# A change to a kernel

A Trainium2 kernel in Tile. Each change is traced through the code before it is run; then its result is given, and at the end why.

## The inputs

From the reference program:

~~~python
D_MODEL = 1024
BATCH = 1
SEQ = 1024
DEPTH = 1
SSD_EXPAND = 2
SSD_D_INNER = SSD_EXPAND * D_MODEL
SSD_HEAD_DIM = 64
SSD_N_HEADS = SSD_D_INNER // SSD_HEAD_DIM
SSD_N_GROUPS = 4
SSD_HEADS_PER_GROUP = SSD_N_HEADS // SSD_N_GROUPS
SSD_D_STATE = 128
SSD_CONV_WIDTH = 4
SSD_CHUNK = 128
SSD_CONV_DIM = SSD_D_INNER + 2 * SSD_N_GROUPS * SSD_D_STATE
DT_MIN = 1e-3
DT_MAX = 1e-1
SC_WIDTH = D_MODEL
SC_CONV_WIDTH = 3
N_BRANCHES = 2
D_FF = 2816
FFN_CONV_WIDTH = 3
EPS = 1e-6
IN_SPLIT_SIZES = (SSD_D_INNER, SSD_CONV_DIM, SSD_N_HEADS,
                  SC_WIDTH, SC_WIDTH, SC_WIDTH, N_BRANCHES * D_MODEL)
D_IN_PROJ = sum(IN_SPLIT_SIZES)
kernel_name = "hybrid_ssd_shortconv_adaln_block"
_drawn_inputs = setup_inputs
def setup_inputs(seed: int = 0) -> dict:
    key = jax.random.key(seed)
    ks = jax.random.split(key, 32)
    f32 = jnp.float32
    def dense(k, fan_in, fan_out, scale=1.0):
        return jax.random.normal(k, (DEPTH, fan_in, fan_out), f32) * (scale * fan_in ** -0.5)
    def gain(k, n):
        return 1.0 + 0.05 * jax.random.normal(k, (DEPTH, n), f32)
    def small(k, shape, s=0.02):
        return s * jax.random.normal(k, shape, f32)
    u = jax.random.uniform(ks[8], (DEPTH, SSD_N_HEADS), f32)
    dt0 = jnp.exp(u * (np.log(DT_MAX) - np.log(DT_MIN)) + np.log(DT_MIN))
    dt_bias = dt0 + jnp.log(-jnp.expm1(-dt0))
    a_log = jnp.log(jax.random.uniform(ks[9], (DEPTH, SSD_N_HEADS), f32, 1.0, 16.0))
    return {
        "x": jax.random.normal(ks[0], (BATCH, SEQ, D_MODEL), f32),
        "c": jax.random.normal(ks[1], (BATCH, D_MODEL), f32),
        "ada_w": dense(ks[2], D_MODEL, 6 * D_MODEL, 0.5),
        "ada_b": small(ks[3], (DEPTH, 6 * D_MODEL)),
        "mix_pre_g": gain(ks[4], D_MODEL),
        "mix_post_g": gain(ks[5], D_MODEL),
        "w_in": dense(ks[6], D_MODEL, D_IN_PROJ),
        "ssd_conv_w": jax.random.normal(ks[7], (DEPTH, SSD_CONV_WIDTH, SSD_CONV_DIM), f32) * SSD_CONV_WIDTH ** -0.5,
        "ssd_conv_b": small(ks[10], (DEPTH, SSD_CONV_DIM)),
        "ssd_dt_bias": dt_bias,
        "ssd_a_log": a_log,
        "ssd_d": 1.0 + 0.1 * jax.random.normal(ks[11], (DEPTH, SSD_N_HEADS), f32),
        "ssd_norm_g": gain(ks[12], SSD_D_INNER),
        "w_ssd_out": dense(ks[13], SSD_D_INNER, D_MODEL),
        "sc_conv_w": jax.random.normal(ks[14], (DEPTH, SC_CONV_WIDTH, SC_WIDTH), f32) * SC_CONV_WIDTH ** -0.5,
        "w_sc_out": dense(ks[15], SC_WIDTH, D_MODEL),
        "w_o": dense(ks[16], D_MODEL, D_MODEL),
        "ffn_pre_g": gain(ks[17], D_MODEL),
        "ffn_post_g": gain(ks[18], D_MODEL),
        "w_up": dense(ks[19], D_MODEL, 2 * D_FF),
        "ffn_conv_w": jax.random.normal(ks[20], (DEPTH, FFN_CONV_WIDTH, 2 * D_FF), f32) * FFN_CONV_WIDTH ** -0.5,
        "ffn_conv_b": small(ks[21], (DEPTH, 2 * D_FF)),
        "w_down": dense(ks[22], D_FF, D_MODEL),
    }
def setup_inputs(seed=0):
    import zlib
    import numpy as np
    out = dict(_drawn_inputs(seed))
    spreads = {}
    factors = {'mix_post_g': 3.4,
     'ssd_conv_b': 8.0,
     'ssd_d': 4.643,
     'ssd_norm_g': 6.223,
     'ffn_pre_g': 2.99,
     'ffn_post_g': 3.975,
     'ffn_conv_b': 7.261}
    for name, (base, spread) in spreads.items():
        noise = np.random.default_rng([zlib.crc32(name.encode()), seed]).standard_normal(out[name].shape)
        drawn = base * np.exp(spread * noise) if base else spread * noise
        out[name] = __import__('jax').numpy.asarray(drawn.astype(out[name].dtype))
    for name, factor in factors.items():
        out[name] = (out[name] * factor).astype(out[name].dtype)
    return out
~~~

## The kernel

This version passes the check below.

~~~python
from contextlib import ExitStack
import concourse.bass as bass
import concourse.tile as tile
from concourse import mybir
from concourse.masks import make_identity
from concourse._compat import with_exitstack
F32 = mybir.dt.float32
F32R = mybir.dt.float32r
BF16 = mybir.dt.bfloat16
AF = mybir.ActivationFunctionType
ALU = mybir.AluOpType
P = 128
T = 1024
D = 1024
KT = D // P
NG = 4
NCH = 8
DFF = 2816
KF = DFF // P
EPS = 1e-6
PACK = [
    ("c", 8), ("ada_b", 48), ("mix_pre_g", 8), ("ffn_pre_g", 8),
    ("mix_post_g", 8), ("ffn_post_g", 8), ("norm_g", 16),
    ("ssd_d", 16), ("ssd_w", 96), ("ssd_b", 24), ("sc_w", 24), ("ffn_w", 132),
    ("ffn_b", 44), ("dt_bias", 1), ("a_log", 1),
]
@with_exitstack
def hybrid_kernel(ctx: ExitStack, tc: tile.TileContext, x, pack, ada_w, w_in,
                  w_ssd, w_sc, w_o, w_up, w_down, out):
    nc = tc.nc
    V, S, G, PE, SY = nc.vector, nc.scalar, nc.gpsimd, nc.tensor, nc.sync
    const = ctx.enter_context(tc.tile_pool(name="const", bufs=1))
    rawp = ctx.enter_context(tc.tile_pool(name="rawp", bufs=4))
    ev = ctx.enter_context(tc.tile_pool(name="ev", bufs=4))
    qp = ctx.enter_context(tc.tile_pool(name="qp", bufs=10))
    act = ctx.enter_context(tc.tile_pool(name="act", bufs=36))
    small = ctx.enter_context(tc.tile_pool(name="small", bufs=4))
    dram = ctx.enter_context(tc.tile_pool(name="dram", bufs=1, space=bass.MemoryType.DRAM))
    class Scope:
        def __init__(self):
            self.es = ExitStack()
        def pool(self, name, bufs, **kw):
            return self.es.enter_context(tc.tile_pool(name=name, bufs=bufs, **kw))
        def psum(self, name, bufs):
            return self.pool(name, bufs, space=bass.MemoryType.PSUM)
        def close(self):
            self.es.close()
    cur = {}
    def evt(name):
        return ev.tile([P, T], F32, tag="ev", name=name)
    def qt(name):
        return qp.tile([P, 512], F32, tag="q", name=name)
    def bank(name):
        return cur["sp"].tile([P, 512], F32, tag="sp", name=name)
    npack = sum(n for _, n in PACK)
    pk = const.tile([P, npack], F32, name="pk")
    SY.dma_start(pk, pack)
    cv = {}
    off = 0
    for nm, n in PACK:
        cv[nm] = pk[:, off:off + n]
        off += n
    ident = const.tile([P, P], F32, name="ident")
    make_identity(nc, ident)
    ones = const.tile([P, P], F32, name="ones")
    G.memset(ones, 1.0)
    nhalf = const.tile([P, 1], F32, name="nhalf")
    G.memset(nhalf, -0.5)
    xbc_d = [dram.tile([P, 6, T], F32, name=f"xbc_d{g}") for g in range(NG)]
    z_d = [dram.tile([P, 4, T], F32, name=f"z_d{g}") for g in range(NG)]
    y_d = [dram.tile([P, 4, T], F32, name=f"y_d{g}") for g in range(NG)]
    ysc_d = [dram.tile([P, T], F32, name=f"ysc_d{i}") for i in range(KT)]
    gate_d = [dram.tile([P, T], F32, name=f"gate_d{i}") for i in range(16)]
    f_d = [dram.tile([P, T], F32, name=f"f_d{i}") for i in range(KF)]
    x1_d = [dram.tile([P, D], F32, name=f"x1_d{i}") for i in range(NCH)]
    g_d = [dram.tile([P, D], F32, name=f"g_d{i}") for i in range(2)]
    h2_d = [dram.tile([P, 512], F32, name=f"h2_d{k}") for k in range(KT)]
    a21_d = [dram.tile([P, 512], F32, name=f"a21_d{k}") for k in range(4)]
    acs_d = dram.tile([NCH, 32, P], F32, name="acs_d")
    def rstd_from(ss, n, name):
        m = small.tile([P, 1], F32, tag="ms", name=name + "_m")
        V.tensor_scalar(m, ss, 1.0 / n, EPS, op0=ALU.mult, op1=ALU.add)
        r = small.tile([P, 1], F32, tag="rstd", name=name)
        G.tensor_tensor(r, m, nhalf, op=ALU.pow)
        return r
    def load_raw(src, name):
        raw = rawp.tile([P, T], F32, tag="raw", name=name + "_raw")
        SY.dma_start(raw, src)
        return raw
    def split(src, hi, lo):
        S.copy(hi, src)
        V.tensor_sub(lo, src, hi.bitcast(F32))
    def load_split(src, name):
        raw = load_raw(src, name)
        hi = cur["wp"].tile([P, T], F32R, tag="hi", name=name + "_hi")
        lo = cur["wp"].tile([P, T], F32R, tag="lo", name=name + "_lo")
        split(raw, hi, lo)
        return [(hi[:, k * P:(k + 1) * P], lo[:, k * P:(k + 1) * P]) for k in range(8)]
    def small_split(src, name):
        hi = cur["ws"].tile([P, 512], F32R, tag="whi", name=name + "_hi")
        lo = cur["ws"].tile([P, 512], F32R, tag="wlo", name=name + "_lo")
        split(src, hi, lo)
        return [(hi[:, k * P:(k + 1) * P], lo[:, k * P:(k + 1) * P]) for k in range(4)]
    def gemm_into(ps, A, W):
        n = len(A)
        for k in range(n):
            wh, wl = W[k]
            for th in range(2):
                ah, al = A[k][th]
                PE.matmul(ps[th], wh, ah, start=(k == 0), stop=False)
                PE.matmul(ps[th], wh, al, start=False, stop=False)
            for th in range(2):
                PE.matmul(ps[th], wl, A[k][th][0], start=False, stop=(k == n - 1))
    def gemm(A, W, name):
        ps = cur["pm"].tile([P, 2, 512], F32, tag="mm", name=name)
        gemm_into([ps[:, 0, :], ps[:, 1, :]], A, W)
        return ps.rearrange("p a b -> p (a b)")
    def product(ps, A, W, first):
        for k in range(4):
            wh, wl = W[k]
            ah, al = A[k]
            skip = not first
            PE.matmul(ps, wh, ah, start=(first and k == 0), stop=False, skip_group_check=skip)
            PE.matmul(ps, wh, al, start=False, stop=False, skip_group_check=skip)
            PE.matmul(ps, wl, ah, start=False, stop=(k == 3), skip_group_check=skip)
    def pair(A, src0, src1, name):
        r0 = load_raw(src0, name + "_0")
        r1 = load_raw(src1, name + "_1")
        b11, b21, b12, b22 = r0[:, 0:512], r0[:, 512:T], r1[:, 0:512], r1[:, 512:T]
        w11 = small_split(b11, name + "_b11")
        w21 = small_split(b21, name + "_b21")
        def tt(n):
            return cur["ws"].tile([P, 512], F32, tag="t", name=f"{name}_{n}", bufs=3)
        t1 = tt("t1")
        V.tensor_sub(t1, b12, b11)
        w1 = small_split(t1, name + "_t1")
        t2 = tt("t2")
        V.tensor_sub(t2, b22, t1)
        w2 = small_split(t2, name + "_t2")
        w22 = small_split(b22, name + "_b22")
        t3 = tt("t3")
        V.tensor_sub(t3, b22, b12)
        w3 = small_split(t3, name + "_t3")
        t4 = tt("t4")
        V.tensor_sub(t4, b21, t2)
        w4 = small_split(t4, name + "_t4")
        p1 = bank(name + "_p1")
        p2 = bank(name + "_p2")
        p5 = bank(name + "_p5")
        u0 = evt(name + "_u0")
        u1 = evt(name + "_u1")
        product(p1, A["11"], w11, True)
        q1 = qt(name + "_q1")
        S.copy(q1, p1)
        product(p2, A["12"], w21, True)
        V.tensor_tensor(u0[:, 0:512], p2, q1, op=ALU.add)
        product(p5, A["s1"], w1, True)
        q5 = qt(name + "_q5")
        S.copy(q5, p5)
        product(p1, A["s2"], w2, False)
        q6 = qt(name + "_q6")
        S.copy(q6, p1)
        product(p5, A["s4"], w22, False)
        V.tensor_tensor(u1[:, 0:512], p5, q6, op=ALU.add)
        product(p1, A["s3"], w3, False)
        V.tensor_tensor(u1[:, 512:T], p1, q5, op=ALU.add)
        product(p1, A["22"], w4, False)
        S.copy(u0[:, 512:T], p1)
        return u0, u1
    def new_act(name, pool=None):
        if pool is None:
            return act.tile([P, 512], F32R, tag="act", name=name)
        return pool.tile([P, 512], F32R, tag="sx", name=name)
    def split_act(src, name, pool=None):
        d = (new_act(name + "h", pool), new_act(name + "l", pool))
        split(src, *d)
        return d
    csil = const.tile([P, 8], F32, name="csil")
    S.activation(csil, cv["c"], AF.Silu)
    def ada_chan(i, name):
        acc = [qt(f"{name}_acc{h}") for h in range(2)]
        for k in range(KT):
            pc = load_raw(ada_w[k * P:(k + 1) * P, i * D:(i + 1) * D], f"{name}_p{k}")
            for h in range(2):
                src = pc[:, h * 512:h * 512 + 512]
                if k == 0:
                    V.tensor_scalar(acc[h], src, csil[:, 0:1], None, op0=ALU.mult)
                else:
                    V.scalar_tensor_tensor(acc[h], src, csil[:, k:k + 1], acc[h], op0=ALU.mult, op1=ALU.add)
        ps = cur["ax"].tile([P, 512], F32, tag=cur["axt"], name=name + "_ps")
        for j in range(KT):
            PE.matmul(ps[:, j:j + 1], acc[j // 4][:, (j % 4) * P:(j % 4 + 1) * P], ones[:, 0:1], start=True, stop=True)
        r = const.tile([P, 8], F32, name=name + "_c")
        V.tensor_add(r, ps[:, 0:8], cv["ada_b"][:, i * 8:(i + 1) * 8])
        return r
    def plus_one(r, g):
        V.scalar_tensor_tensor(r, r, 1.0, cv[g], op0=ALU.add, op1=ALU.mult)
        return r
    def ada_gate(i, g, dst, name):
        r = ada_chan(i, name)
        V.tensor_mul(r, r, cv[g])
        for hf in range(2):
            d = qt(f"{name}_d{hf}")
            for j in range(4):
                V.tensor_scalar(d[:, j * P:(j + 1) * P], ident, r[:, hf * 4 + j:hf * 4 + j + 1], None, op0=ALU.mult)
            ps = bank(f"{name}_ps{hf}")
            PE.matmul(ps, ones, d, start=True, stop=True)
            e = qt(f"{name}_e{hf}")
            S.copy(e, ps)
            SY.dma_start(dst[:, hf * 512:hf * 512 + 512], e)
    junk = const.tile([P, D], BF16, name="junk")
    def sumsq(src, name):
        ss = small.tile([P, 1], F32, tag="ss", name=name)
        S.activation(junk, src, AF.Square, accum_out=ss)
        return ss
    def channels(tiles, th, s, b, name):
        for k in range(KT):
            ps = bank(f"{name}_t{th}_{k}")
            for j in range(4):
                PE.transpose(ps[:, j * P:(j + 1) * P], tiles[j][:, k * P:(k + 1) * P], ident)
            t = qt(f"{name}_a{th}_{k}")
            S.activation(t, ps, AF.Identity, scale=s[:, k:k + 1], bias=b[:, k:k + 1])
            yield t
    def build_lower(ts, A, name, plain=None):
        keep = {"21": [], "s1": []}
        for k, t in enumerate(ts):
            if k < 4:
                u = cur["sx"].tile([P, 512], F32, tag="sx", name=f"{name}_k21_{k}")
                G.tensor_copy(u, t)
                keep["21"].append(u)
                if plain is not None:
                    SY.dma_start(a21_d[k], t)
                    plain.append(split_act(t, f"{name}21_{k}", cur["sx"]))
            else:
                A["22"].append(split_act(t, f"{name}22_{k}"))
                u = cur["sx"].tile([P, 512], F32, tag="sx", name=f"{name}_ks1_{k}")
                G.tensor_tensor(u, t, keep["21"][k - 4], op=ALU.add)
                keep["s1"].append(u)
                A["s1"].append(split_act(u, f"{name}s1_{k}"))
        return keep
    def build_upper(ts, A, keep, name):
        for k, t in enumerate(ts):
            if k < 4:
                A["11"].append(split_act(t, f"{name}11_{k}"))
                s2t, s3t = keep["s1"][k], keep["21"][k]
                G.tensor_tensor(s2t, s2t, t, op=ALU.subtract)
                A["s2"].append(split_act(s2t, f"{name}s2_{k}", None if k < 2 else cur["sx"]))
                G.tensor_tensor(s3t, t, s3t, op=ALU.subtract)
                A["s3"].append(split_act(s3t, f"{name}s3_{k}", cur["sx"]))
            else:
                A["12"].append(split_act(t, f"{name}12_{k}"))
                G.tensor_tensor(t, t, keep["s1"][k - 4], op=ALU.subtract)
                A["s4"].append(split_act(t, f"{name}s4_{k}", cur["sx"]))
    def operands():
        return {n: [] for n in ("11", "12", "22", "s1", "s2", "s3", "s4")}
    def pair_scope():
        ph = Scope()
        cur["sx"] = ph.pool("sx", 20)
        cur["ws"] = ph.pool("ws", 7)
        cur["sp"] = ph.psum("b7", 7)
        cur["ax"], cur["axt"] = ph.psum("ax", 1), "ax"
        return ph
    ph = pair_scope()
    tokS = const.tile([P, NCH, 4, 32], F32, name="tokS")
    def load_x(th):
        xs = []
        for j in range(4):
            i = th * 4 + j
            xt = evt(f"x{i}")
            SY.dma_start(xt, x[i * P:(i + 1) * P, :])
            r = rstd_from(sumsq(xt, f"xss{i}"), D, f"xr{i}")
            V.tensor_scalar(xt, xt, r, None, op0=ALU.mult)
            xs.append(xt)
        return xs
    xs = load_x(1)
    s1 = plus_one(ada_chan(1, "sc1"), "mix_pre_g")
    sh1 = ada_chan(0, "sh1")
    A1 = operands()
    a21 = []
    keep = build_lower(channels(xs, 1, s1, sh1, "h"), A1, "h", a21)
    build_upper(channels(load_x(0), 0, s1, sh1, "h"), A1, keep, "h")
    def dt_gemm():
        raw = load_raw(w_in[0], "wdt")
        W = small_split(raw[:, 0:512], "wdt0") + small_split(raw[:, 512:T], "wdt1")
        pss = [bank("dtps0"), bank("dtps1")]
        Ap = [(A1["11"][k], a21[k]) for k in range(4)] + [(A1["12"][k], A1["22"][k]) for k in range(4)]
        gemm_into(pss, Ap, W)
        for th in range(2):
            S.activation(dtv[:, th * 512:th * 512 + 512], pss[th], AF.Identity, bias=cv["dt_bias"])
    def dt_phase():
        nega = const.tile([P, 1], F32, name="nega")
        S.activation(nega, cv["a_log"], AF.Exp)
        V.tensor_scalar(nega, nega, -1.0, None, op0=ALU.mult)
        for th in range(2):
            v = dtv[:, th * 512:th * 512 + 512]
            e = qt(f"dt_e{th}")
            V.scalar_tensor_tensor(e, v, -1.0, v, op0=ALU.mult, op1=ALU.min)
            S.activation(e, e, AF.Exp)
            u = qt(f"dt_u{th}")
            V.tensor_scalar(u, e, 1.0, None, op0=ALU.add)
            l = qt(f"dt_l{th}")
            S.activation(l, u, AF.Ln)
            V.tensor_scalar(v, v, 0.0, None, op0=ALU.max)
            V.tensor_add(v, v, l)
            V.scalar_tensor_tensor(e, u, -1.0, e, op0=ALU.add, op1=ALU.subtract)
            V.reciprocal(u, u)
            V.tensor_mul(e, e, u)
            V.tensor_sub(v, v, e)
            a = qt(f"dt_a{th}")
            V.tensor_scalar(a, v, nega, None, op0=ALU.mult)
            cs = qt(f"dt_cs{th}")
            for c in range(4):
                sl = slice(c * P, (c + 1) * P)
                V.tensor_tensor_scan(cs[:, sl], ones, a[:, sl], 0.0, op0=ALU.mult, op1=ALU.add)
            SY.dma_start(acs_d[th * 4:th * 4 + 4].rearrange("c h l -> h c l"),
                         cs[0:32, :].rearrange("h (c l) -> h c l", c=4))
            st = qt(f"dt_st{th}")
            S.copy(st[0:32, :], cs[0:32, :])
            V.tensor_copy(st[32:64, :], v[32:64, :])
            S.activation(st[64:96, :], cs[64:96, :], AF.Exp)
            for c in range(4):
                sl = slice(c * P, (c + 1) * P)
                S.activation(st[96:128, sl], cs[96:128, sl], AF.Exp, scale=-1.0,
                             bias=cs[96:128, c * P + P - 1:c * P + P])
            ps = bank(f"tokps{th}")
            for j in range(4):
                PE.transpose(ps[:, j * P:(j + 1) * P], st[:, j * P:(j + 1) * P], ident)
            V.tensor_copy(tokS[:, th * 4:th * 4 + 4], ps.rearrange("p (c q h) -> p c q h", c=4, q=4))
    dtv = evt("dtv")
    dt_gemm()
    def xbc_pair(g, j):
        us = pair(A1, w_in[1 + g * 10 + j], w_in[1 + g * 10 + j + 1], f"x{g}_{j}")
        for o in range(2):
            u = us[o]
            t = g * 6 + j + o
            w = cv["ssd_w"][:, t * 4:t * 4 + 4]
            v = evt(f"xv{t}")
            S.activation(v, u, AF.Identity, scale=w[:, 3:4], bias=cv["ssd_b"][:, t:t + 1])
            for k in (2, 1, 0):
                s = 3 - k
                V.scalar_tensor_tensor(v[:, s:], u[:, :T - s], w[:, k:k + 1], v[:, s:], op0=ALU.mult, op1=ALU.add)
            S.activation(v, v, AF.Silu)
            SY.dma_start(xbc_d[g][:, j + o, :], v)
    def z_pair(g, j):
        us = pair(A1, w_in[1 + g * 10 + 6 + j], w_in[1 + g * 10 + 7 + j], f"z{g}_{j}")
        for o in range(2):
            S.activation(us[o], us[o], AF.Silu)
            SY.dma_start(z_d[g][:, j + o, :], us[o])
    for g in range(NG):
        for j in range(0, 6, 2):
            xbc_pair(g, j)
        if g == 0:
            dt_phase()
        for j in range(0, 4, 2):
            z_pair(g, j)
    ph.close()
    wps = Scope()
    cur["wp"] = wps.pool("wp", 2)
    pss = Scope()
    cur["pm"] = pss.psum("pm", 2)
    cur["sp"] = pss.psum("sp", 4)
    cur["ax"], cur["axt"] = cur["sp"], "sp"
    for k in range(4):
        t = qt(f"a21r{k}")
        SY.dma_start(t, a21_d[k])
        a21[k] = split_act(t, f"a21b_{k}")
    A1p = [(A1["11"][k], a21[k]) for k in range(4)] + [(A1["12"][k], A1["22"][k]) for k in range(4)]
    ph = Scope()
    ld = ph.pool("ld", 2)
    sw = ph.pool("sw", 1)
    mask = sw.tile([P, P], F32, name="mask")
    G.memset(mask, 1.0)
    G.affine_select(out=mask, in_=mask, pattern=[[1, P]], base=0, channel_multiplier=-1,
                    compare_op=ALU.is_ge, fill=0.0)
    def bc(ap, n):
        return ap.unsqueeze(2).to_broadcast([P, ap.shape[1], n])
    pend = []
    def ssd_late():
        pn, y2, r, nm, yo, g, c = pend.pop(0)
        rs = sw.tile([P, P], F32, tag="rs", name=f"rs{nm}", bufs=2)
        V.tensor_scalar(rs, ident, r, None, op0=ALU.mult)
        tc.keep_in_program_order(PE.matmul(pn[:, 0:P], ones, rs, start=True, stop=True))
        V.tensor_tensor(y2, y2, pn[:, 0:P].unsqueeze(1).to_broadcast([P, 4, P]), op=ALU.mult)
        if c % 2 == 1:
            SY.dma_start(y_d[g][:, :, (c - 1) * P:(c + 1) * P], yo)
    def ssd_group(g):
        state = None
        xb = zt = yo = None
        for c in range(NCH):
            nm = f"{g}_{c}"
            if c % 2 == 0:
                tsl = slice(c * P, c * P + 256)
                xb = ld.tile([P, 6, 256], F32, tag="xb", name=f"xb{nm}")
                SY.dma_start(xb, xbc_d[g][:, :, tsl])
                zt = ld.tile([P, 4, 256], F32, tag="zt", name=f"zt{nm}")
                SY.dma_start(zt, z_d[g][:, :, tsl])
                yo = ld.tile([P, 4, 256], F32, tag="yo", name=f"yo{nm}")
            cs = slice((c % 2) * P, (c % 2) * P + P)
            hs = slice(g * 8, g * 8 + 8)
            E = ld.tile([P, 8, P], F32, tag="E", name=f"E{nm}")
            SY.dma_start(E.rearrange("p h l -> p (h l)"),
                         acs_d[c, hs, :].rearrange("h l -> (h l)").partition_broadcast(P))
            if c < NCH - 1 and c > 0:
                cd = small.tile([P, 8], F32, tag="cd", name=f"cd{nm}")
                S.activation(cd, E[:, :, P - 1], AF.Exp)
            tS = tokS[:, c]
            ps = bank(f"xT{nm}")
            for i in range(4):
                PE.transpose(ps[:, i * P:(i + 1) * P], xb[:, i, cs], ident)
            xdt = sw.tile([P, 8, 64], F32, tag="xdt", name=f"xdt{nm}", bufs=2)
            V.tensor_tensor(xdt, ps.rearrange("p (h d) -> p h d", h=8), bc(tS[:, 1, hs], 64), op=ALU.mult)
            pb = bank(f"BT{nm}")
            PE.matmul(pb[:, P:2 * P], xb[:, 4, cs], xb[:, 5, cs], start=True, stop=True)
            sm = sw.tile([P, P], F32, tag="sm", name=f"sm{nm}")
            V.tensor_tensor(sm, pb[:, P:2 * P], mask, op=ALU.mult)
            if c < NCH - 1:
                PE.transpose(pb[:, 0:P], xb[:, 4, cs], ident)
                Bt = sw.tile([P, P], F32, tag="Bt", name=f"Bt{nm}")
                S.copy(Bt, pb[:, 0:P])
                xw = sw.tile([P, 8, 64], F32, tag="xw", name=f"xw{nm}")
                G.tensor_tensor(xw, xdt, bc(tS[:, 3, hs], 64), op=ALU.mult)
            for h in range(8):
                V.tensor_scalar(E[:, h, :], E[:, h, :], tS[:, 0, g * 8 + h:g * 8 + h + 1], 0.0,
                                op0=ALU.subtract, op1=ALU.min)
            S.activation(E, E, AF.Exp)
            V.tensor_tensor(E, E, sm.unsqueeze(1).to_broadcast([P, 8, P]), op=ALU.mult)
            pd = bank(f"yd{nm}")
            for h in range(8):
                PE.matmul(pd[:, h * 64:(h + 1) * 64], E[:, h, :], xdt[:, h, :], start=True, stop=True)
            y = sw.tile([P, 512], F32, tag="y", name=f"y{nm}", bufs=2)
            if c > 0:
                po = bank(f"yoff{nm}")
                PE.matmul(po, xb[:, 5, cs], state, start=True, stop=True)
                V.tensor_tensor(y.rearrange("p (h d) -> p h d", h=8), po.rearrange("p (h d) -> p h d", h=8),
                                bc(tS[:, 2, hs], 64), op=ALU.mult)
                V.tensor_tensor(y, pd, y, op=ALU.add)
            else:
                S.copy(y, pd)
            if c < NCH - 1:
                pst = bank(f"st{nm}")
                PE.matmul(pst, Bt, xw.rearrange("p h d -> p (h d)"), start=True, stop=True)
                ns = sw.tile([P, 512], F32, tag="state", name=f"state{nm}", bufs=2)
                if c > 0:
                    G.tensor_tensor(ns.rearrange("p (h d) -> p h d", h=8),
                                    state.rearrange("p (h d) -> p h d", h=8), bc(cd, 64), op=ALU.mult)
                    V.tensor_tensor(ns, pst, ns, op=ALU.add)
                else:
                    S.copy(ns, pst)
                state = ns
            pt = bank(f"yT{nm}")
            for i in range(4):
                ins = PE.transpose(pt[:, i * P:(i + 1) * P], y[:, i * P:(i + 1) * P], ident)
            tc.keep_in_program_order(ins)
            if pend:
                ssd_late()
            y2 = yo[:, :, cs]
            for i in range(4):
                V.scalar_tensor_tensor(yo[:, i, cs], xb[:, i, cs], cv["ssd_d"][:, g * 4 + i:g * 4 + i + 1],
                                       pt[:, i * P:(i + 1) * P], op0=ALU.mult, op1=ALU.add)
            V.tensor_tensor(y2, y2, zt[:, :, cs], op=ALU.mult)
            sq = sw.tile([P, 4, P], F32, tag="sq", name=f"sq{nm}", bufs=2)
            S.activation(sq, y2, AF.Square)
            V.tensor_tensor(sq[:, 0:2, :], sq[:, 0:2, :], sq[:, 2:4, :], op=ALU.add)
            V.tensor_tensor(sq[:, 0, :], sq[:, 0, :], sq[:, 1, :], op=ALU.add)
            pn = bank(f"nrm{nm}")
            PE.matmul(pn[:, P:P + 1], sq[:, 0, :], ones[:, 0:1], start=True, stop=True)
            r = rstd_from(pn[:, P:P + 1], 512, f"yr{nm}")
            pend.append((pn, y2, r, nm, yo, g, c))
    def sc_tile(i):
        W = load_split(w_in[41 + i * 3], f"wsc{i}")
        pc = gemm(A1p, W, f"scc{i}")
        ct = evt(f"sct{i}")
        S.copy(ct, pc)
        W = load_split(w_in[41 + i * 3 + 1], f"wsh{i}")
        ph = gemm(A1p, W, f"sch{i}")
        V.tensor_tensor(ct, ph, ct, op=ALU.mult)
        w = cv["sc_w"][:, i * 3:i * 3 + 3]
        u = evt(f"scu{i}")
        S.activation(u, ct, AF.Copy, scale=w[:, 2:3])
        for k in (1, 0):
            s = 2 - k
            V.scalar_tensor_tensor(u[:, s:], ct[:, :T - s], w[:, k:k + 1], u[:, s:], op0=ALU.mult, op1=ALU.add)
        W = load_split(w_in[41 + i * 3 + 2], f"wsb{i}")
        pb = gemm(A1p, W, f"scb{i}")
        V.tensor_tensor(u, pb, u, op=ALU.mult)
        SY.dma_start(ysc_d[i], u)
    def gate_tile(i):
        W = load_split(w_in[65 + i], f"wg{i}")
        ps = gemm(A1p, W, f"gps{i}")
        u = evt(f"gu{i}")
        S.activation(u, ps, AF.Tanh, scale=0.5)
        SY.dma_start(gate_d[i], u)
    jobs = [(sc_tile, i) for i in range(8)] + [(gate_tile, i) for i in range(16)]
    cuts = [0, 4, 8, 12, 24]
    for g in range(NG):
        ssd_group(g)
        if g == NG - 1:
            ssd_late()
        for fn, i in jobs[cuts[g]:cuts[g + 1]]:
            fn(i)
        if g == 0:
            ada_gate(2, "mix_post_g", g_d[0], "gt1")
        elif g == 1:
            s2 = plus_one(ada_chan(4, "sc2"), "ffn_pre_g")
        elif g == 2:
            sh2 = ada_chan(3, "sh2")
            ada_gate(5, "ffn_post_g", g_d[1], "gt2")
    ph.close()
    cur["pm"] = cur["sp"] = None
    pss.close()
    pss = Scope()
    cur["pm"] = pss.psum("pm3", 3)
    cur["sp"] = pss.psum("sp2", 2)
    ph = Scope()
    b2 = ph.pool("b2", 27)
    gp = ph.pool("gp", 1)
    G1 = gp.tile([P, D], F32, name="G1")
    SY.dma_start(G1, g_d[0])
    def slot(pool, name):
        if pool is act:
            return act.tile([P, 512], F32R, tag="act", name=name)
        return pool.tile([P, 512], F32R, tag="b2", name=name)
    def reload_split(src, g, pool, name):
        t = qt(name + "_r")
        SY.dma_start(t, src)
        d = (slot(pool, name + "h"), slot(pool, name + "l"))
        if g is None:
            split(t, *d)
        else:
            S.activation(d[0], t, AF.Copy, scale=g)
            V.scalar_tensor_tensor(d[1], t, g, d[0].bitcast(F32), op0=ALU.mult, op1=ALU.subtract)
        return d
    def mm3(ps, A, W, k, n):
        (ah, al), (wh, wl) = A, W
        PE.matmul(ps, wh, ah, start=(k == 0), stop=False)
        PE.matmul(ps, wh, al, start=False, stop=False)
        PE.matmul(ps, wl, ah, start=False, stop=(k == n - 1))
    def branches(th):
        tsl = slice(th * 512, th * 512 + 512)
        Ay = [reload_split(y_d[k // 4][:, k % 4, tsl], cv["norm_g"][:, k:k + 1], b2 if k < 13 else act, f"y{th}_{k}")
              for k in range(16)]
        As = [reload_split(ysc_d[k][:, tsl], None, act, f"ys{th}_{k}") for k in range(KT)]
        mix = []
        for i in range(KT):
            gts = []
            for o in range(2):
                gt = qt(f"gt{th}_{i}_{o}")
                SY.dma_start(gt, gate_d[2 * i + o][:, tsl])
                gts.append(gt)
            ps = cur["pm"].tile([P, 2, 512], F32, tag="mm", name=f"bps{th}_{i}")
            for h in range(2):
                W = load_split(w_ssd[h * 8 + i], f"wy{th}_{i}_{h}")
                for k in range(8):
                    mm3(ps[:, 0, :], Ay[h * 8 + k], W[k], h * 8 + k, 16)
            W = load_split(w_sc[i], f"ws{th}_{i}")
            for k in range(8):
                mm3(ps[:, 1, :], As[k], W[k], k, 8)
            for o in range(2):
                V.scalar_tensor_tensor(gts[o], gts[o], 1.0, ps[:, o, :], op0=ALU.add, op1=ALU.mult)
            V.tensor_add(gts[0], gts[0], gts[1])
            pool = act if i < 7 else b2
            d = (slot(pool, f"mix{th}_{i}h"), slot(pool, f"mix{th}_{i}l"))
            S.activation(d[0], gts[0], AF.Copy, scale=0.5)
            V.scalar_tensor_tensor(d[1], gts[0], 0.5, d[0].bitcast(F32), op0=ALU.mult, op1=ALU.subtract)
            mix.append(d)
        return mix
    def out_pair(th, jp, mix):
        xts, pss_ = [], []
        for j in (2 * jp, 2 * jp + 1):
            i = th * 4 + j
            pss_.append(cur["pm"].tile([P, 2, 512], F32, tag="mm", name=f"ops{i}"))
        for k in range(KT):
            raw = load_raw(w_o[k * P:(k + 1) * P, :], f"wo{th}_{jp}_{k}")
            wh = cur["wp"].tile([P, T], F32R, tag="hi", name=f"woh{th}_{jp}_{k}")
            wl = cur["wp"].tile([P, T], F32R, tag="lo", name=f"wol{th}_{jp}_{k}")
            split(raw, wh, wl)
            mh, ml = mix[k]
            for q in range(2):
                js = slice((2 * jp + q) * P, (2 * jp + q + 1) * P)
                ps = pss_[q]
                for oh in range(2):
                    os = slice(oh * 512, oh * 512 + 512)
                    PE.matmul(ps[:, oh, :], mh[:, js], wh[:, os], start=(k == 0), stop=False)
                    PE.matmul(ps[:, oh, :], mh[:, js], wl[:, os], start=False, stop=False)
                for oh in range(2):
                    os = slice(oh * 512, oh * 512 + 512)
                    PE.matmul(ps[:, oh, :], ml[:, js], wh[:, os], start=False, stop=(k == KT - 1))
        res = []
        for q in range(2):
            i = th * 4 + 2 * jp + q
            xt = load_raw(x[i * P:(i + 1) * P, :], f"xr{i}")
            pf = pss_[q].rearrange("p a b -> p (a b)")
            r = rstd_from(sumsq(pf, f"oss{i}"), D, f"or{i}")
            t = evt(f"ot{i}")
            V.scalar_tensor_tensor(t, pf, r, G1, op0=ALU.mult, op1=ALU.mult)
            V.tensor_add(t, t, xt)
            SY.dma_start(x1_d[i], t)
            r2 = rstd_from(sumsq(t, f"o2s{i}"), D, f"o2r{i}")
            V.tensor_scalar(t, t, r2, None, op0=ALU.mult)
            res.append(t)
        return res
    m1 = branches(1)
    xn = out_pair(1, 0, m1) + out_pair(1, 1, m1)
    for k, t in enumerate(channels(xn, 1, s2, sh2, "f")):
        SY.dma_start(h2_d[k], t)
    m0 = branches(0)
    xn = out_pair(0, 0, m0) + out_pair(0, 1, m0)
    ph.close()
    pss.close()
    wps.close()
    ph = pair_scope()
    A2 = operands()
    def lower():
        for k in range(KT):
            t = qt(f"h2r{k}")
            SY.dma_start(t, h2_d[k])
            yield t
    keep = build_lower(lower(), A2, "f")
    build_upper(channels(xn, 0, s2, sh2, "f"), A2, keep, "f")
    for i in range(KF):
        us = pair(A2, w_up[2 * i], w_up[2 * i + 1], f"u{i}")
        vs = []
        for j in range(2):
            t = j * KF + i
            w = cv["ffn_w"][:, t * 3:t * 3 + 3]
            v = evt(f"uv{i}_{j}")
            S.activation(v, us[j], AF.Identity, scale=w[:, 2:3], bias=cv["ffn_b"][:, t:t + 1])
            for k in (1, 0):
                s = 2 - k
                V.scalar_tensor_tensor(v[:, s:], us[j][:, :T - s], w[:, k:k + 1], v[:, s:], op0=ALU.mult, op1=ALU.add)
            if j == 0:
                S.activation(v, v, AF.Silu)
            vs.append(v)
        V.tensor_mul(vs[0], vs[0], vs[1])
        SY.dma_start(f_d[i], vs[0])
    ph.close()
    ph = Scope()
    wd = ph.pool("wd", 5)
    fa = ph.pool("fa", 14)
    gp = ph.pool("gp", 1)
    cur["sp"] = ph.psum("b8", 8)
    G2 = gp.tile([P, D], F32, name="G2")
    SY.dma_start(G2, g_d[1])
    LAST = 5
    def down_mm(pss, op, j, k):
        fh, fl, wh, wl = op
        js = slice(j * P, (j + 1) * P)
        for oh in range(2):
            os = slice(oh * 512, oh * 512 + 512)
            PE.matmul(pss[j][oh], fh[:, js], wh[:, os], start=(k == 0), stop=False)
            PE.matmul(pss[j][oh], fh[:, js], wl[:, os], start=False, stop=False)
        for oh in range(2):
            os = slice(oh * 512, oh * 512 + 512)
            PE.matmul(pss[j][oh], fl[:, js], wh[:, os], start=False, stop=(k == KF - 1))
    for th in range(2):
        pss = [[bank(f"dps{th}_{j}_{oh}") for oh in range(2)] for j in range(4)]
        ops = []
        for k in range(KF):
            raw = qt(f"fr{th}_{k}")
            SY.dma_start(raw, f_d[k][:, th * 512:th * 512 + 512])
            fh = new_act(f"fh{th}_{k}")
            if k % 2:
                fl = fa.tile([P, 512], F32R, tag="fa", name=f"fl{th}_{k}")
            else:
                fl = new_act(f"fl{th}_{k}")
            split(raw, fh, fl)
            wr = load_raw(w_down[k * P:(k + 1) * P, :], f"wd{th}_{k}")
            wh = wd.tile([P, T], F32R, tag="hi", name=f"wd_hi{th}_{k}")
            wl = wd.tile([P, T], F32R, tag="lo", name=f"wd_lo{th}_{k}")
            split(wr, wh, wl)
            ops.append((fh, fl, wh, wl))
            if k < KF - LAST:
                for j in range(4):
                    down_mm(pss, ops[k], j, k)
        for j in range(4):
            i = th * 4 + j
            for k in range(KF - LAST, KF):
                down_mm(pss, ops[k], j, k)
            xt = load_raw(x1_d[i], f"x1r{i}")
            t = evt(f"dt{i}")
            S.copy(t[:, 0:512], pss[j][0])
            V.tensor_copy(t[:, 512:T], pss[j][1])
            r = rstd_from(sumsq(t, f"dss{i}"), D, f"dr{i}")
            V.scalar_tensor_tensor(t, t, r, G2, op0=ALU.mult, op1=ALU.mult)
            V.tensor_add(t, t, xt)
            SY.dma_start(out[0, i * P:(i + 1) * P, :], t)
    ph.close()
def _layout(a):
    import numpy as np
    def g(n):
        return np.asarray(a[n])
    def cm(v):
        return v.reshape(-1, P).T
    xbc0, dt0, b0, c0, h0, g0 = 2048, 5120, 5152, 6176, 7200, 8224
    w = g("w_in")[0]
    cols = []
    for gi in range(NG):
        cols += [xbc0 + gi * 512 + j * P for j in range(4)]
        cols += [xbc0 + 2048 + gi * P, xbc0 + 2560 + gi * P]
        cols += [gi * 512 + j * P for j in range(4)]
    for i in range(8):
        cols += [c0 + i * P, h0 + i * P, b0 + i * P]
    for i in range(8):
        cols += [g0 + i * P, g0 + 1024 + i * P]
    def tiles(m, cs):
        return np.stack([m[:, c:c + P].reshape(-1, P, P).transpose(1, 0, 2).reshape(P, -1) for c in cs])
    wdt = w[:, dt0:dt0 + 32]
    wdt = np.concatenate([wdt] * 4, axis=1)
    w_in = np.concatenate([tiles(wdt, [0]), tiles(w, cols)])
    ws = g("w_ssd_out")[0]
    oc = [i * P for i in range(8)]
    w_ssd = np.concatenate([tiles(ws[:1024], oc), tiles(ws[1024:], oc)])
    w_sc = tiles(g("w_sc_out")[0], oc)
    w_up = tiles(g("w_up")[0], [j * DFF + i * P for i in range(KF) for j in range(2)])
    order = []
    for gi in range(NG):
        order += [gi * 4 + j for j in range(4)] + [16 + gi, 20 + gi]
    def conv(v, order=None):
        k, n = v.shape
        r = v.reshape(k, n // P, P).transpose(2, 1, 0)
        if order is not None:
            r = r[:, order]
        return r.reshape(P, -1)
    parts = {
        "c": cm(g("c")[0]),
        "ada_b": cm(g("ada_b")[0]),
        "mix_pre_g": cm(g("mix_pre_g")[0]),
        "ffn_pre_g": cm(g("ffn_pre_g")[0]),
        "mix_post_g": cm(g("mix_post_g")[0]),
        "ffn_post_g": cm(g("ffn_post_g")[0]),
        "norm_g": cm(g("ssd_norm_g")[0]),
        "ssd_d": cm(np.repeat(g("ssd_d")[0], 64)),
        "ssd_w": conv(g("ssd_conv_w")[0], order),
        "ssd_b": cm(g("ssd_conv_b")[0])[:, order],
        "sc_w": conv(g("sc_conv_w")[0]),
        "ffn_w": conv(g("ffn_conv_w")[0]),
        "ffn_b": cm(g("ffn_conv_b")[0]),
        "dt_bias": np.tile(g("ssd_dt_bias")[0], 4)[:, None],
        "a_log": np.tile(g("ssd_a_log")[0], 4)[:, None],
    }
    for n, k in PACK:
        assert parts[n].shape == (P, k), (n, parts[n].shape)
    pack = np.concatenate([parts[n] for n, _ in PACK], axis=1)
    arrs = [g("x")[0], pack, g("ada_w")[0], w_in, w_ssd, w_sc, g("w_o")[0], w_up, g("w_down")[0]]
    return [np.ascontiguousarray(v) for v in arrs]
_NAMES = ["x", "pack", "ada_w", "w_in", "w_ssd", "w_sc", "w_o", "w_up", "w_down"]
def kernel(**inputs):
    import concourse.bacc as _bacc
    from concourse.bass_utils import run_bass_kernel_spmd as _run
    nc = _bacc.Bacc("TRN2", target_bir_lowering=False, num_devices=1)
    arrays, args = {}, []
    for name, a in zip(_NAMES, _layout(inputs)):
        arrays[f"in_{name}_dram"] = a
        args.append(nc.dram_tensor(f"in_{name}_dram", a.shape, mybir.dt.from_np(a.dtype), kind="ExternalInput").ap())
    args.append(nc.dram_tensor("out_0_dram", (1, T, D), F32, kind="ExternalOutput").ap())
    with tile.TileContext(nc) as tc:
        hybrid_kernel(tc, *args)
    r = _run(nc, [arrays], core_ids=[0])
    return r.results[0]["out_0_dram"]
~~~

## The check

Each version is built for the chip and then run in the instruction-level simulator with its race detector on. The run must end, and the outputs must be finite and agree with the reference within bounds. A version can fail by a data race, a semaphore race, a deadlock, NaN or inf, wrong values, a read of memory that it has not written, or a refusal by the build. The simulator fills memory that was never written with NaN and refuses most reads of bytes that still belong to an earlier tile. Tile gives a tile its slot at its first write; tiles of one tag take their slots in the order in which the code first writes them, while other ready work may be reordered; a deadlock over slots is found when the kernel is built. The race detector takes semaphore waits and drains, with what follows from them, as order. Queue order serves between TensorE's matmuls and transposes, except in the row-tile case below; on another engine it does not order a compute instruction's write after an earlier compute instruction's read, whatever the distance. It also counts as data races, when nothing orders them, two engines on one PSUM bank and 32-partition quadrant, reads included; two matmuls from different row tiles of one tiling mode into one bank and quadrant; and two Pool instructions in which different Q7 cores both read or both write the same 16 partitions, the cores being counted from each operand's start partition. A wait on an engine's compute instruction covers its earlier compute instructions. Most reads of SBUF or PSUM bytes last written under another tensor's name are refused, padding included.

## Change 1, to the kernel above

~~~diff
--- before.py
+++ after.py
@@ -122,7 +122,9 @@
             skip = not first
             PE.matmul(ps, wh, ah, start=(first and k == 0), stop=False, skip_group_check=skip)
             PE.matmul(ps, wh, al, start=False, stop=False, skip_group_check=skip)
-            PE.matmul(ps, wl, ah, start=False, stop=(k == 3), skip_group_check=skip)
+            ins = PE.matmul(ps, wl, ah, start=False, stop=(k == 3), skip_group_check=skip)
+        return ins
+    last = [None]
     def pair(A, src0, src1, name):
         r0 = load_raw(src0, name + "_0")
         r1 = load_raw(src1, name + "_1")
@@ -164,7 +166,7 @@
         V.tensor_tensor(u1[:, 0:512], p5, q6, op=ALU.add)
         product(p1, A["s3"], w3, False)
         V.tensor_tensor(u1[:, 512:T], p1, q5, op=ALU.add)
-        product(p1, A["22"], w4, False)
+        last[0] = product(p1, A["22"], w4, False)
         S.copy(u0[:, 512:T], p1)
         return u0, u1
     def new_act(name, pool=None):
@@ -177,12 +179,17 @@
         return d
     csil = const.tile([P, 8], F32, name="csil")
     S.activation(csil, cv["c"], AF.Silu)
-    def ada_chan(i, name):
+    def ada_chan(i, name, early=False):
         acc = [qt(f"{name}_acc{h}") for h in range(2)]
         for k in range(KT):
-            pc = load_raw(ada_w[k * P:(k + 1) * P, i * D:(i + 1) * D], f"{name}_p{k}")
+            if not early:
+                pc = load_raw(ada_w[k * P:(k + 1) * P, i * D:(i + 1) * D], f"{name}_p{k}")
             for h in range(2):
-                src = pc[:, h * 512:h * 512 + 512]
+                if early:
+                    src = cur["ws"].tile([P, 512], F32, tag="whi", name=f"{name}_p{k}_{h}")
+                    SY.dma_start(src, ada_w[k * P:(k + 1) * P, i * D + h * 512:i * D + h * 512 + 512])
+                else:
+                    src = pc[:, h * 512:h * 512 + 512]
                 if k == 0:
                     V.tensor_scalar(acc[h], src, csil[:, 0:1], None, op0=ALU.mult)
                 else:
@@ -213,28 +220,29 @@
         ss = small.tile([P, 1], F32, tag="ss", name=name)
         S.activation(junk, src, AF.Square, accum_out=ss)
         return ss
-    def channels(tiles, th, s, b, name):
+    def channels(tiles, th, s, b, name, low=False):
         for k in range(KT):
             ps = bank(f"{name}_t{th}_{k}")
             for j in range(4):
                 PE.transpose(ps[:, j * P:(j + 1) * P], tiles[j][:, k * P:(k + 1) * P], ident)
-            t = qt(f"{name}_a{th}_{k}")
+            if th == 1 and k < 4 and low:
+                t = cur["sx"].tile([P, 512], F32, tag="sx", name=f"{name}_k21_{k}")
+            else:
+                t = qt(f"{name}_a{th}_{k}")
             S.activation(t, ps, AF.Identity, scale=s[:, k:k + 1], bias=b[:, k:k + 1])
             yield t
     def build_lower(ts, A, name, plain=None):
         keep = {"21": [], "s1": []}
         for k, t in enumerate(ts):
             if k < 4:
-                u = cur["sx"].tile([P, 512], F32, tag="sx", name=f"{name}_k21_{k}")
-                G.tensor_copy(u, t)
-                keep["21"].append(u)
+                keep["21"].append(t)
                 if plain is not None:
                     SY.dma_start(a21_d[k], t)
                     plain.append(split_act(t, f"{name}21_{k}", cur["sx"]))
             else:
                 A["22"].append(split_act(t, f"{name}22_{k}"))
                 u = cur["sx"].tile([P, 512], F32, tag="sx", name=f"{name}_ks1_{k}")
-                G.tensor_tensor(u, t, keep["21"][k - 4], op=ALU.add)
+                V.tensor_add(u, t, keep["21"][k - 4])
                 keep["s1"].append(u)
                 A["s1"].append(split_act(u, f"{name}s1_{k}"))
         return keep
@@ -266,19 +274,24 @@
         xs = []
         for j in range(4):
             i = th * 4 + j
-            xt = evt(f"x{i}")
-            SY.dma_start(xt, x[i * P:(i + 1) * P, :])
+            src = x[i * P:(i + 1) * P, :]
+            if th:
+                xt = evt(f"x{i}")
+                SY.dma_start(xt, src)
+            else:
+                xt = load_raw(src, f"x{i}")
             r = rstd_from(sumsq(xt, f"xss{i}"), D, f"xr{i}")
             V.tensor_scalar(xt, xt, r, None, op0=ALU.mult)
             xs.append(xt)
         return xs
-    xs = load_x(1)
-    s1 = plus_one(ada_chan(1, "sc1"), "mix_pre_g")
-    sh1 = ada_chan(0, "sh1")
+    xs1 = load_x(1)
+    s1 = plus_one(ada_chan(1, "sc1", True), "mix_pre_g")
+    xs0 = load_x(0)
+    sh1 = ada_chan(0, "sh1", True)
     A1 = operands()
     a21 = []
-    keep = build_lower(channels(xs, 1, s1, sh1, "h"), A1, "h", a21)
-    build_upper(channels(load_x(0), 0, s1, sh1, "h"), A1, keep, "h")
+    keep = build_lower(channels(xs1, 1, s1, sh1, "h", True), A1, "h", a21)
+    build_upper(channels(xs0, 0, s1, sh1, "h"), A1, keep, "h")
     def dt_gemm():
         raw = load_raw(w_in[0], "wdt")
         W = small_split(raw[:, 0:512], "wdt0") + small_split(raw[:, 512:T], "wdt1")
@@ -315,16 +328,19 @@
             SY.dma_start(acs_d[th * 4:th * 4 + 4].rearrange("c h l -> h c l"),
                          cs[0:32, :].rearrange("h (c l) -> h c l", c=4))
             st = qt(f"dt_st{th}")
-            S.copy(st[0:32, :], cs[0:32, :])
+            S.mul(st[0:32, :], cs[0:32, :], -1.0)
             V.tensor_copy(st[32:64, :], v[32:64, :])
-            S.activation(st[64:96, :], cs[64:96, :], AF.Exp)
+            S.copy(st[64:96, :], cs[64:96, :])
             for c in range(4):
                 sl = slice(c * P, (c + 1) * P)
                 S.activation(st[96:128, sl], cs[96:128, sl], AF.Exp, scale=-1.0,
                              bias=cs[96:128, c * P + P - 1:c * P + P])
+            yield st
+    def dt_finish(sts):
+        for th in range(2):
             ps = bank(f"tokps{th}")
             for j in range(4):
-                PE.transpose(ps[:, j * P:(j + 1) * P], st[:, j * P:(j + 1) * P], ident)
+                tc.keep_in_program_order(PE.transpose(ps[:, j * P:(j + 1) * P], sts[th][:, j * P:(j + 1) * P], ident))
             V.tensor_copy(tokS[:, th * 4:th * 4 + 4], ps.rearrange("p (c q h) -> p c q h", c=4, q=4))
     dtv = evt("dtv")
     dt_gemm()
@@ -350,9 +366,12 @@
         for j in range(0, 6, 2):
             xbc_pair(g, j)
         if g == 0:
-            dt_phase()
+            sts = list(dt_phase())
         for j in range(0, 4, 2):
             z_pair(g, j)
+        if g == 1:
+            tc.keep_in_program_order(last[0])
+            dt_finish(sts)
     ph.close()
     wps = Scope()
     cur["wp"] = wps.pool("wp", 2)
@@ -377,7 +396,7 @@
     pend = []
     def ssd_late():
         pn, y2, r, nm, yo, g, c = pend.pop(0)
-        rs = sw.tile([P, P], F32, tag="rs", name=f"rs{nm}", bufs=2)
+        rs = sw.tile([P, P], F32, tag="rs", name=f"rs{nm}")
         V.tensor_scalar(rs, ident, r, None, op0=ALU.mult)
         tc.keep_in_program_order(PE.matmul(pn[:, 0:P], ones, rs, start=True, stop=True))
         V.tensor_tensor(y2, y2, pn[:, 0:P].unsqueeze(1).to_broadcast([P, 4, P]), op=ALU.mult)
@@ -400,6 +419,10 @@
             E = ld.tile([P, 8, P], F32, tag="E", name=f"E{nm}")
             SY.dma_start(E.rearrange("p h l -> p (h l)"),
                          acs_d[c, hs, :].rearrange("h l -> (h l)").partition_broadcast(P))
+            if c > 0:
+                Cs = sw.tile([P, 8, P], F32, tag="Cs", name=f"Cs{nm}", bufs=2)
+                S.activation(Cs, E, AF.Exp)
+                V.tensor_tensor(Cs, Cs, xb[:, 5, cs].unsqueeze(1).to_broadcast([P, 8, P]), op=ALU.mult)
             if c < NCH - 1 and c > 0:
                 cd = small.tile([P, 8], F32, tag="cd", name=f"cd{nm}")
                 S.activation(cd, E[:, :, P - 1], AF.Exp)
@@ -420,37 +443,30 @@
                 xw = sw.tile([P, 8, 64], F32, tag="xw", name=f"xw{nm}")
                 G.tensor_tensor(xw, xdt, bc(tS[:, 3, hs], 64), op=ALU.mult)
             for h in range(8):
-                V.tensor_scalar(E[:, h, :], E[:, h, :], tS[:, 0, g * 8 + h:g * 8 + h + 1], 0.0,
-                                op0=ALU.subtract, op1=ALU.min)
-            S.activation(E, E, AF.Exp)
-            V.tensor_tensor(E, E, sm.unsqueeze(1).to_broadcast([P, 8, P]), op=ALU.mult)
-            pd = bank(f"yd{nm}")
-            for h in range(8):
-                PE.matmul(pd[:, h * 64:(h + 1) * 64], E[:, h, :], xdt[:, h, :], start=True, stop=True)
-            y = sw.tile([P, 512], F32, tag="y", name=f"y{nm}", bufs=2)
-            if c > 0:
-                po = bank(f"yoff{nm}")
-                PE.matmul(po, xb[:, 5, cs], state, start=True, stop=True)
-                V.tensor_tensor(y.rearrange("p (h d) -> p h d", h=8), po.rearrange("p (h d) -> p h d", h=8),
-                                bc(tS[:, 2, hs], 64), op=ALU.mult)
-                V.tensor_tensor(y, pd, y, op=ALU.add)
-            else:
-                S.copy(y, pd)
+                S.activation(E[:, h, :], E[:, h, :], AF.Exp, bias=tS[:, 0, g * 8 + h:g * 8 + h + 1])
+            V.scalar_tensor_tensor(E, E, 1.0, sm.unsqueeze(1).to_broadcast([P, 8, P]), op0=ALU.min, op1=ALU.mult)
+            pt = bank(f"y{nm}")
+            for j in range(4):
+                def ymm(o, lhs, rhs, first, last):
+                    return PE.matmul(pt[o * 64:o * 64 + 64, j * P:j * P + P], lhs[:, 2 * j + o, :], rhs[:, 2 * j + o, :],
+                                     start=first, stop=last)
+                for o in range(2):
+                    ins = ymm(o, xdt, E, True, c == 0)
+                if c > 0:
+                    for o in range(2):
+                        ins = ymm(o, state, Cs, False, True)
+            tc.keep_in_program_order(ins)
             if c < NCH - 1:
                 pst = bank(f"st{nm}")
                 PE.matmul(pst, Bt, xw.rearrange("p h d -> p (h d)"), start=True, stop=True)
-                ns = sw.tile([P, 512], F32, tag="state", name=f"state{nm}", bufs=2)
+                pst = pst.rearrange("p (h d) -> p h d", h=8)
+                ns = sw.tile([P, 8, 64], F32, tag="state", name=f"state{nm}", bufs=2)
                 if c > 0:
-                    G.tensor_tensor(ns.rearrange("p (h d) -> p h d", h=8),
-                                    state.rearrange("p (h d) -> p h d", h=8), bc(cd, 64), op=ALU.mult)
+                    G.tensor_tensor(ns, state, bc(cd, 64), op=ALU.mult)
                     V.tensor_tensor(ns, pst, ns, op=ALU.add)
                 else:
                     S.copy(ns, pst)
                 state = ns
-            pt = bank(f"yT{nm}")
-            for i in range(4):
-                ins = PE.transpose(pt[:, i * P:(i + 1) * P], y[:, i * P:(i + 1) * P], ident)
-            tc.keep_in_program_order(ins)
             if pend:
                 ssd_late()
             y2 = yo[:, :, cs]
@@ -458,7 +474,7 @@
                 V.scalar_tensor_tensor(yo[:, i, cs], xb[:, i, cs], cv["ssd_d"][:, g * 4 + i:g * 4 + i + 1],
                                        pt[:, i * P:(i + 1) * P], op0=ALU.mult, op1=ALU.add)
             V.tensor_tensor(y2, y2, zt[:, :, cs], op=ALU.mult)
-            sq = sw.tile([P, 4, P], F32, tag="sq", name=f"sq{nm}", bufs=2)
+            sq = sw.tile([P, 4, P], F32, tag="sq", name=f"sq{nm}")
             S.activation(sq, y2, AF.Square)
             V.tensor_tensor(sq[:, 0:2, :], sq[:, 0:2, :], sq[:, 2:4, :], op=ALU.add)
             V.tensor_tensor(sq[:, 0, :], sq[:, 0, :], sq[:, 1, :], op=ALU.add)
@@ -535,11 +551,14 @@
         PE.matmul(ps, wh, ah, start=(k == 0), stop=False)
         PE.matmul(ps, wh, al, start=False, stop=False)
         PE.matmul(ps, wl, ah, start=False, stop=(k == n - 1))
-    def branches(th):
+    def branch_loads(th):
         tsl = slice(th * 512, th * 512 + 512)
         Ay = [reload_split(y_d[k // 4][:, k % 4, tsl], cv["norm_g"][:, k:k + 1], b2 if k < 13 else act, f"y{th}_{k}")
               for k in range(16)]
         As = [reload_split(ysc_d[k][:, tsl], None, act, f"ys{th}_{k}") for k in range(KT)]
+        return Ay, As
+    def branches(th, Ay, As):
+        tsl = slice(th * 512, th * 512 + 512)
         mix = []
         for i in range(KT):
             gts = []
@@ -599,11 +618,13 @@
             V.tensor_scalar(t, t, r2, None, op0=ALU.mult)
             res.append(t)
         return res
-    m1 = branches(1)
-    xn = out_pair(1, 0, m1) + out_pair(1, 1, m1)
+    m1 = branches(1, *branch_loads(1))
+    xn = out_pair(1, 0, m1)
+    ops0 = branch_loads(0)
+    xn += out_pair(1, 1, m1)
     for k, t in enumerate(channels(xn, 1, s2, sh2, "f")):
         SY.dma_start(h2_d[k], t)
-    m0 = branches(0)
+    m0 = branches(0, *ops0)
     xn = out_pair(0, 0, m0) + out_pair(0, 1, m0)
     ph.close()
     pss.close()
@@ -612,7 +633,10 @@
     A2 = operands()
     def lower():
         for k in range(KT):
-            t = qt(f"h2r{k}")
+            if k < 4:
+                t = cur["sx"].tile([P, 512], F32, tag="sx", name=f"h2r{k}")
+            else:
+                t = qt(f"h2r{k}")
             SY.dma_start(t, h2_d[k])
             yield t
     keep = build_lower(lower(), A2, "f")
~~~

### Trace

1. Hunks in order.
   - `product` returns its last matmul, and `last[0]` keeps the one of `A["22"]`.
   - `ada_chan(early)` loads [P,512] pieces into tag `whi` (7 slots) instead of `raw`.
   - `channels(low)` writes k<4 into `sx`, and `build_lower` keeps that tile itself. The ks1 add moves to Vector.
   - `load_x(0)` moves ahead of `sh1` and into `rawp`.
   - `dt_phase` stores -cs and plain cs, then yields `st`. `dt_finish` transposes after group 1.
   - SSD: `Cs` is new (2 × 4096 B), `rs` and `sq` drop to one buffer, and `y`, `yd`, `yoff`, `yT` go. Exp comes before min, and y^T is accumulated in one bank `pt`.
   - `branch_loads(0)` is issued before `out_pair(1,1)`. `lower()` puts k<4 in `sx`.

2. Space in bytes. `const`: 1792+512+512+32+32+2048+192+4096+32 = 9248. raw+ev+q+act = 16384+16384+20480+73728 = 126976. `small` = 512. Together 136736. The pair scope adds 40960 (`sx`) and 17×2048 = 34816, giving 212512. The SSD scope adds `wp` 16384, `ld` 2×18432 = 36864, and `sw` 512+512+4096+512+512+2048+4096+2048+8192 = 22528, which is again 212512. The usable space is about 208 KiB (about 212,800), so both fit with about 300 to spare.

3. Can the first phase lock over slots? `sx` has 20. `build_lower` takes 4 k21 + 8 a21 + 4 ks1 = 16. In the upper pass, k=0 and k=1 each take 2 for s3 and free one k21, leaving 2 free. `dt_gemm` needs `load_raw(w_in[0])`, and all four `raw` slots now hold xs0. Those are released after the upper transposes of k=7. These need banks (freed by each activation) and q tiles: eight t in ten slots, t4..t7 being held by the s4 splits. Neither needs an `sx` slot. So the transposes finish, `wdt` loads, `dt_gemm` k=0 uses 11_0 and a21_0, and slots free. The `act` tag holds exactly 36 (22, s1, 11, 12 at 8 each, s2 at 4). No cycle.

4. Early `ada_chan`: 32 pieces through 7 `whi` slots, each written by DMA and read by one Vector operation before release; `pc` is unused in that arm. In `build_upper`, `G.tensor_tensor(s3t, t, s3t...)` overwrites k21, which the DMA to `a21_d` and the splits read earlier. Tile orders those accesses on the same tile.

5. FFN scope: 8 `sx` at the start of the upper pass, 16 after k=3. Each later k frees its ks1 in the subtraction before taking 2: 17, 18, 19, 20. It fits.

6. `dt_finish`: two `st` tiles hold 2 of 10 q slots through groups 0 and 1, and pairs use three at a time. All four 32-row strips of `st` are written: -cs, v, cs, and the decay factor. The kept order runs from `last[0]`, an earlier matmul, to the transposes, then to the SSD ones, all forward. tokS is written before `ssd_group` reads it.

7. Values of y. `lhs` = xdt[:,2j+o,:] is [128,64] and `rhs` = E[:,h,:] is [128,128], giving out[d,l] on partitions o*64. `state` [n,h,d] with Cs = C[n,l]·exp(acs_l) gives the carried term. Row o*64+d of column block j is channel j*128+o*64+d, the layout of the removed transpose. E is broadcast over partitions, so Cs is right on each n. `Cs` and `cd` read E before the in-place exps.

8. Written bits. For c>0 the sequence in block j is: o=0 start, o=1 start, o=0 add, o=1 add. The PSUM page of the Trainium skill has `first_mm` clear the bank over the quadrants written. o=0 covers quadrants 0-1 and o=1 covers 2-3, so neither clears the other. Block j+1's start clears bits of block j after j is complete. Could the scheduler lift j=1's start over j=0's add, which waits for `state`? Tile's tracking is by bank and gives two TensorE instructions in one bank queue order, so that swap is excluded. K is 128 everywhere, hence no differing row tiles.

9. Exp before min. The activation computes exp(acs_l - acs_s) per head. For l<s this is positive: with A up to 16 and dt around 0.1, the sum over 127 steps can exceed 200, and exp gives +inf. Then `V.scalar_tensor_tensor(E, E, 1.0, sm..., op0=ALU.min, op1=ALU.mult)` makes min(inf,1)=1 and multiplies by the masked 0. No inf·0 is formed, because min comes first. For l≥s the exponent is ≤0 up to rounding. The result equals the old one. An infinite intermediate does exist. The check as worded demands finite outputs; whether a transient inf in E is refused is not settled by the printed lines.

10. Banks in SSD: four `sp`. nrm(c-1), xT, BT and y fit, and st takes xT's slot after xdt. `ssd_late` of c-1 is traced after y(c), and y(c) needs nothing held by it. nrm(c) can take the bank of y or BT, both freed by Vector or Scalar reads. `rs` and `sq` with one buffer only wait for the preceding matmul. `yo` has two slots for one pending chunk.

11. `branch_loads(0)`: `act` holds 14 mix tiles and takes 6+16 = 22, which is 36. `b2`: mix7 holds 2 of 27, and 26 are wanted. The last, y0_12l, waits until `out_pair(1,1)` frees mix7. That function uses raw, `wp`, `pm` and ev only, so it proceeds; one q tile stays held meanwhile. The later `channels` tiles have nine q slots.

12. Operands: activation bias is [P,1] SBUF; the min/mult inputs all start at partition 0; `pst` is the sole PSUM input of its add; GpSimd touches SBUF only.

13. Weighing: slots, banks and values close. The riskiest new access is the unclamped exp in E, closed for the result by `op0=ALU.min` before the multiply by `sm`. What remains is a check on transient infinities. Next is the open o=0 group beside o=1's start, closed by separate quadrants. The forecast is a pass, with E the likeliest failure.

Verdict before the run: it passes the check (chance of passing: 66 in 100).

### Result

The version produced NaN or inf.

~~~text
NonfiniteError: dt.float32@E0_0_3809_set+768:[[1024, 128], [1, 128]]_acted has 13 nonfinite elements, 0.079345703125%
~~~

## Trying a fix

Step 9 found the infinite intermediate; the message shows that it is refused. Tile `E0_0` at offset 768 is head 6 of group 0, chunk 0, with 13 nonfinite values. The exponent must be bounded before `AF.Exp`; the unused `tS[:, 2, hs]`, holding plain cs, supplies the bound while keeping the bias form.

~~~diff
--- before.py
+++ after.py
@@ -443,4 +443,5 @@
                 xw = sw.tile([P, 8, 64], F32, tag="xw", name=f"xw{nm}")
                 G.tensor_tensor(xw, xdt, bc(tS[:, 3, hs], 64), op=ALU.mult)
+            V.tensor_tensor(E, E, bc(tS[:, 2, hs], P), op=ALU.min)
             for h in range(8):
                 S.activation(E[:, h, :], E[:, h, :], AF.Exp, bias=tS[:, 0, g * 8 + h:g * 8 + h + 1])
~~~

With E = min(acs_l, cs_s), adding -cs_s gives at most zero, so every exp is at most about 1. `Cs` and `cd` are traced before the in-place minimum, and Tile orders their reads ahead of it. No tile or byte is added. The remaining risk is hidden behind chunk 0: the accumulation groups of `pt` for c > 0, which this message did not reach. A pass is likely. Chance of passing: 85 in 100.

The patched version passed the check.

The run confirms that bounding E before `AF.Exp` clears the message and that the `pt` accumulation for c > 0 agrees with the reference; the patched version was not run on a chip. Step 9 found the infinity but left open whether it is refused; the message settled that. The patch cures the overflow itself. It gives up a little of the change: one more Vector pass over E per chunk. The per-head bias form stays, and `op0=ALU.min` with 1.0 now guards rounding at most.

## Why change 1 failed

The check's "NaN or inf" covers a tile on the way to the output: the simulator objects at the activation's own write, before the later minimum runs. The original kernel was protected by `op0=ALU.subtract, op1=ALU.min` with 0.0 ahead of Exp.

On a chip (not run) only the checker objects, by the code: min with 1.0 turns inf into 1, and the masked `sm` multiplies it by 0.

The trace in hindsight. Step 9 found the place and the size: "exp gives +inf". It then went wrong at "whether a transient inf in E is refused is not settled by the printed lines", and step 13 forecast a pass with that point open. The check also lists "NaN or inf" as a failure of its own beside "wrong values", without limiting it to the outputs. Step 9 leaned on the sentence about finite outputs alone.

Its arithmetic was enough: 16·0.1·127 is about 203, well over the 88.7 or so at which fp32 exp overflows, and `a_log` and `dt_bias` are drawn over those ranges for 32 heads. The removed line with `op1=ALU.min` before `AF.Exp` showed what the clamp had been for.

Recounted, the sums of step 2 (212512 twice) and the slot counts of steps 3, 5 and 11 hold. In step 11, "raw, `wp`, `pm` and ev only" leaves out `small`, from which `out_pair` also takes tiles; the waiting load holds no slot there, so the conclusion stands. The runs showed no second fault, and the layout of step 7 stands in the patched version, which passed.

To carry over. When a clamp or mask is moved from before an exp to after it, bound the exponent over all elements, the masked ones included; in this check an inf in an intermediate tile fails even if the next instruction removes it.
